# A change to a kernel

A Trainium2 kernel in Tile for eight cores. Each change is traced through the code before it is run; then its result is given, and at the end why.

## The inputs

From the reference program:

~~~python
D_MODEL = 1024
BATCH = 1
SEQ = 256
DEPTH = 2
N_META = 16
HEAD_DIM = 64
N_Q_HEADS = 8
N_KV_HEADS = 2
GROUP = N_Q_HEADS // N_KV_HEADS
ATTN_WIDTH = N_Q_HEADS * HEAD_DIM
KV_WIDTH = N_KV_HEADS * HEAD_DIM
WINDOW = 128
BLOCK = 128
CONV_CH = D_MODEL // 2
CONV_WIDTH = 31
N_BUCKETS = 32
MAX_DISTANCE = 128
D_FF = 2816
N_EXPERTS = 8
TOP_K = 2
D_EXPERT = 1408
N_DENSE = (DEPTH + 1) // 2
N_MOE = DEPTH // 2
ALPHA = (2 * DEPTH) ** 0.25
BETA = (8 * DEPTH) ** -0.25
LN_EPS = 1e-5
Q_END = ATTN_WIDTH
K_END = Q_END + KV_WIDTH
V_END = K_END + KV_WIDTH
GLU_END = V_END + 2 * CONV_CH
GA_END = GLU_END + D_MODEL
GC_END = GA_END + D_MODEL
IN_WIDTH = GC_END
kernel_name = "hybrid_swa_conformer_moe_deepnorm"
_drawn_inputs = setup_float32
def setup_float32(seed: int = 0) -> dict:
    key = jax.random.key(0)
    ks = iter(jax.random.split(key, 32))
    n = lambda shape, s: jax.random.normal(next(ks), shape, jnp.float32) * s
    D = D_MODEL
    return {
        "x": n((BATCH, SEQ, D), 1.0),
        "meta_tokens": n((N_META, D), 1.0),
        "emb_ln_g": 1.0 + n((D,), 0.02),
        "emb_ln_b": n((D,), 0.02),
        "rel_bias": n((N_BUCKETS, N_Q_HEADS), 0.5),
        "w_in": n((DEPTH, D, IN_WIDTH), D ** -0.5),
        "conv_dw": n((DEPTH, CONV_WIDTH, CONV_CH), CONV_WIDTH ** -0.5),
        "conv_b": n((DEPTH, CONV_CH), 0.02),
        "conv_ln_g": 1.0 + n((DEPTH, CONV_CH), 0.02),
        "conv_ln_b": n((DEPTH, CONV_CH), 0.02),
        "sinks": n((DEPTH, N_Q_HEADS), 0.5),
        "w_attn_proj": n((DEPTH, ATTN_WIDTH, D), ATTN_WIDTH ** -0.5),
        "w_conv_proj": n((DEPTH, CONV_CH, D), CONV_CH ** -0.5),
        "w_out": n((DEPTH, D, D), BETA * D ** -0.5),
        "ln1_g": 1.0 + n((DEPTH, D), 0.02),
        "ln1_b": n((DEPTH, D), 0.02),
        "ffn_w_gate": n((N_DENSE, D, D_FF), D ** -0.5),
        "ffn_w_up": n((N_DENSE, D, D_FF), D ** -0.5),
        "ffn_w_down": n((N_DENSE, D_FF, D), BETA * D_FF ** -0.5),
        "router": n((N_MOE, D, N_EXPERTS), D ** -0.5),
        "moe_w_gate": n((N_MOE, N_EXPERTS, D, D_EXPERT), D ** -0.5),
        "moe_w_up": n((N_MOE, N_EXPERTS, D, D_EXPERT), D ** -0.5),
        "moe_w_down": n((N_MOE, N_EXPERTS, D_EXPERT, D), BETA * D_EXPERT ** -0.5),
        "ln2_g": 1.0 + n((DEPTH, D), 0.02),
        "ln2_b": n((DEPTH, D), 0.02),
    }
def setup_float32(seed=0):
    import zlib
    import numpy as np
    out = dict(_drawn_inputs(seed))
    spreads = {}
    factors = {'conv_b': 4.655, 'conv_ln_g': 14.124, 'conv_ln_b': 14.635, 'sinks': 8.0, 'rel_bias': 2.727}
    for name, (base, spread) in spreads.items():
        noise = np.random.default_rng([zlib.crc32(name.encode()), seed]).standard_normal(out[name].shape)
        drawn = base * np.exp(spread * noise) if base else spread * noise
        out[name] = __import__('jax').numpy.asarray(drawn.astype(out[name].dtype))
    for name, factor in factors.items():
        out[name] = (out[name] * factor).astype(out[name].dtype)
    return out
def setup_inputs():
    return {k: jnp.asarray(v).astype(jnp.bfloat16) for k, v in setup_float32(0).items()}
~~~

## The kernel

This version passes the check below.

~~~python
import math
import ml_dtypes
import numpy as np
import concourse.bass as bass
from concourse import mybir
BF = mybir.dt.bfloat16
F32 = mybir.dt.float32
I32 = mybir.dt.int32
AF = mybir.ActivationFunctionType
OP = mybir.AluOpType
AX = mybir.AxisListType
G8 = [list(range(8))]
ALPHA = float((2 * 2) ** 0.25)
EPS = 1e-5
MASK = -30000.0
ORDER = ""
ALL = ("core_a", "core_b", "hbm")
def input_shard_spec():
    return {
        "rel_bias": (None, ALL),
        "conv_dw": (None, None, ALL),
        "conv_b": (None, ALL),
        "conv_ln_g": (None, ALL),
        "conv_ln_b": (None, ALL),
        "sinks": (None, ALL),
        "w_attn_proj": (None, None, ALL),
        "w_conv_proj": (None, None, ALL),
        "w_out": (None, ALL, None),
        "ffn_w_gate": (None, None, ALL),
        "ffn_w_up": (None, None, ALL),
        "ffn_w_down": (None, ALL, None),
        "moe_w_gate": (None, ALL, None, None),
        "moe_w_up": (None, ALL, None, None),
        "moe_w_down": (None, ALL, None, None),
    }
def _bucket(d):
    n = np.maximum(d, 0)
    nf = np.maximum(n, 1).astype(np.float32)
    large = 16 + (np.log(nf / np.float32(16)) / np.float32(np.log(128 / 16)) * 16).astype(np.int32)
    return np.where(n < 16, n, np.minimum(large, 31))
def _onehot():
    dists = [255 - np.arange(384), 271 - np.arange(272)]
    banded = [True, False]
    cols = []
    for d, banded_ in zip(dists, banded):
        m = np.zeros((33, len(d)), np.float32)
        b = _bucket(d)
        bad = ((d < 0) | (d >= 128)) if banded_ else np.zeros(len(d), bool)
        for i in range(len(d)):
            m[32 if bad[i] else b[i], i] = 1.0
        cols.append(m)
    return np.concatenate(cols, 1)
def kernel(tc, ins, outs):
    nc = tc.nc
    from contextlib import ExitStack
    with ExitStack() as es:
        cp = es.enter_context(tc.tile_pool(name="const", bufs=1))
        wp = es.enter_context(tc.tile_pool(name="wts", bufs=1))
        sp = es.enter_context(tc.tile_pool(name="work", bufs=1))
        gp = es.enter_context(tc.tile_pool(name="gath", bufs=1))
        pp = es.enter_context(tc.tile_pool(name="ps", bufs=4, space=bass.MemoryType.PSUM))
        dp = es.enter_context(tc.tile_pool(name="dram", bufs=1, space=bass.MemoryType.DRAM))
        _Kernel(nc, tc, ins, outs, cp, wp, sp, gp, pp, dp).run()
class _Kernel:
    def __init__(self, nc, tc, ins, outs, cp, wp, sp, gp, pp, dp):
        self.nc, self.tc, self.ins, self.outs = nc, tc, ins, outs
        self.cp, self.wp, self.sp, self.gp, self.pp, self.dp = cp, wp, sp, gp, pp, dp
        self.ncoll = 0
    def mm_ps(self, g):
        return self.pp.tile([128, 512], F32, tag=f"mm{g}", bufs=2, name="mm")
    def st_ps(self, g):
        return self.pp.tile([128, 512], F32, tag=f"st{g}", bufs=1, name="st")
    def tp_ps(self, g, n):
        return self.pp.tile([128, n], BF, tag=f"tp{g}", bufs=1, name="tp")
    def wk(self, g, shape, dt, name, tag=None):
        return self.sp.tile(shape, dt, name=name, tag=(tag or name) + str(g))
    def rsqrt(self, out, x, a, e, p=slice(0, 128)):
        self.rsqrt_seed(out, x, a, p)
        self.rsqrt_step(out, x, a, e)
    def rsqrt_seed(self, out, x, a, p=slice(0, 128)):
        nc = self.nc
        nc.scalar.activation(a, x.bitcast(I32), AF.Exp, scale=2 * self.seed_scale, bias=self.seedb[p, 0:1])
        nc.scalar.activation(out, x.bitcast(I32), AF.Exp, scale=self.seed_scale, bias=self.seedb[p, 1:2])
    def rsqrt_step(self, out, x, a, e):
        nc = self.nc
        nc.vector.tensor_tensor(e, a, x, OP.mult)
        nc.vector.scalar_tensor_tensor(a, e, -10.0 / 3.0, e, OP.add, OP.mult)
        nc.vector.scalar_tensor_tensor(out, a, 5.0, out, OP.add, OP.mult)
    def sig2(self, out, t, x):
        self.nc.vector.scalar_tensor_tensor(out, t, 1.0, x, OP.add, OP.mult)
    def coll(self, src, dst, inc_kw, feed=0):
        tc = self.tc
        self.ncoll += 1
        with tc.collective(
            replica_groups=G8, shared_outs=[dst], sems=1, stream=f"x{self.ncoll}"
        ) as cc:
            (r,) = cc.sems
            inc = cc.remote_dma_broadcast_einops(dst, src, remote_sem=r, **inc_kw)
            trig = cc.last_trigger
            cc.wait_inc(r, inc, acquire=[dst])
        while self.lazy and feed > 0:
            size, fn = self.lazy.pop(0)
            feed -= size
            d = fn()
            tc.add_manual_dep(
                d.ins, trig.ins.name,
                mybir.DependencyInfo(mybir.DependencyClass.Sync, mybir.DependencyReason.DATA),
                reason="weights behind the exchange",
            )
    def allgather(self, src, dims, dt, name, tag, feed):
        e = self.gp.tile([128, 8] + dims, dt, name=name, tag=tag)
        self.coll(src, e[:].rearrange("p r a b -> p r (a b)") if len(dims) == 2 else e[:],
                  dict(repeat="R p f -> S p R f"), feed)
        return e
    def interleave(self, gens):
        free = {}
        step = 0
        live = [[t, i, gen, None] for i, (t, gen) in enumerate(gens)]
        while live:
            ready = [e for e in live if e[1] == int(ORDER[step])] if step < len(ORDER) else [e for e in live if e[3] is None or e[3] in self.flags]
            e = min(ready, key=lambda e: (max(e[0], self.flags.get(e[3], 0.0)) + 1.5 * (e[1] == 1), e[1]))
            step += 1
            now = max(e[0], self.flags.get(e[3], 0.0))
            e[3] = None
            self.now = now
            try:
                spec = next(e[2])
            except StopIteration:
                live.remove(e)
                continue
            for eng, cost in spec:
                if eng == "W":
                    e[3] = cost
                elif eng == "F":
                    self.flags[cost] = now
                elif eng == "L":
                    now += cost
                else:
                    now = max(now, free.get(eng, 0.0)) + cost
                    free[eng] = now
                    now += 0.15
            e[0] = now
    def load_consts(self):
        nc, ins, cp, sp = self.nc, self.ins, self.cp, self.sp
        bf = ml_dtypes.bfloat16
        eye = np.eye(128, dtype=np.float32)
        i64 = np.concatenate([np.eye(64), np.eye(64)], 0).astype(np.float32)
        packed = np.concatenate([eye[::-1], i64], 1).astype(bf)
        idc = nc.inline_tensor(eye.astype(bf), name="id_const")
        pk = nc.inline_tensor(np.ascontiguousarray(packed), name="pk_const")
        oh = nc.inline_tensor(np.ascontiguousarray(_onehot().astype(bf)), name="oh_const")
        xa = sp.tile([128, 1024], BF, name="xa", tag="gt0")
        xm = sp.tile([16, 1024], BF, name="xm", tag="part0")
        xb = sp.tile([128, 1024], BF, name="xb", tag="gt1")
        self.xs = [xa, xm, xb]
        idt = cp.tile([128, 128], BF, name="idt")
        nc.scalar.preload_act_table_set("exp_and_others")
        rb = cp.tile([33, 1], BF, name="rb")
        nc.vector.memset(rb[:], MASK)
        ohs = sp.tile([33, 656], BF, name="ohs", tag="mact1")
        ve = cp.tile([16, 128], BF, name="ve")
        put = nc.sync.dma_start
        put(out=xa[:], in_=ins["x"][0, 0:128])
        put(out=xm[:], in_=ins["meta_tokens"][:, :])
        put(out=idt[:], in_=idc[:, :])
        put(out=rb[0:32, :], in_=ins["rel_bias"][:, :])
        put(out=ohs[:], in_=oh[:, :])
        put(out=ve[0:8, :], in_=ins["emb_ln_g"].rearrange("(k p) -> k p", p=128))
        put(out=ve[8:16, :], in_=ins["emb_ln_b"].rearrange("(k p) -> k p", p=128))
        put(out=xb[:], in_=ins["x"][0, 128:256])
        self.ident = idt[:]
        self.ve = ve
        small = nc.gpsimd.dma_start
        self.seed_scale = -0.5 * math.log(2.0) / 2**23
        self.seedb = cp.tile([128, 2], F32, name="seedb")
        nc.vector.memset(self.seedb[:, 0:1], math.log(2.0) * (127 - 0.043))
        nc.vector.memset(self.seedb[:, 1:2], 0.5 * math.log(2.0) * (127 - 0.043) + math.log(0.375))
        self.ones = cp.tile([128, 128], BF, name="ones")
        nc.vector.memset(self.ones[:], 1.0)
        self.avg = cp.tile([128, 128], BF, name="avg")
        nc.vector.memset(self.avg[:], 1.0 / 1024)
        self.cavg = cp.tile([128, 1], BF, name="cavg")
        nc.vector.memset(self.cavg[:], 1.0 / 512)
        self.pk = cp.tile([128, 192], BF, name="pk")
        small(out=self.pk[:], in_=pk[:, :])
        self.rev = self.pk[:, 0:128]
        self.i64 = self.pk[:, 128:192]
        dws = []
        for l in range(2):
            d = cp.tile([16, 128], BF, name=f"dwr{l}")
            nc.vector.memset(d[:], 0.0)
            dws.append(d)
        def dwload(l):
            small(out=dws[l][0:15, :], in_=ins["conv_dw"][l, 0:30].rearrange("(a b) c -> a (b c)", b=2))
            small(out=dws[l][15:16, 0:64], in_=ins["conv_dw"][l, 30:31])
        dwload(0)
        self.vt = cp.tile([96, 128], BF, name="vt")
        nc.vector.memset(self.vt[:], 0.0)
        self.snk = cp.tile([1, 2], BF, name="snk")
        def vecload():
            small(out=self.snk[:], in_=ins["sinks"].rearrange("a b -> b a"))
            row = 64
            for nm in ("conv_b", "conv_ln_g", "conv_ln_b"):
                small(out=self.vt[row:row + 2, 64:128], in_=ins[nm][:, :])
                row += 2
            row = 0
            for nm in ("ln1_g", "ln1_b", "ln2_g", "ln2_b"):
                small(out=self.vt[row:row + 16, :], in_=ins[nm].rearrange("l (k p) -> (l k) p", p=128))
                row += 16
            dwload(1)
        self.vecload = vecload
        self.consts2 = (dws, ohs, rb)
    def bias_vec(self):
        nc, cp = self.nc, self.cp
        dws, ohs, rb = self.consts2
        self.gvt = cp.tile([1, 656], BF, name="gv")
        self.gps = [self.st_ps(0), self.st_ps(1)]
        for (o, n), ps in zip(((0, 384), (384, 272)), self.gps):
            nc.tensor.matmul(ps[0:1, 0:n], lhsT=rb[:], rhs=ohs[:, o:o + n], start=True, stop=True)
    def bias_store(self):
        nc = self.nc
        self.hank = self.cp.tile([128, 400], BF, name="hank")
        for (o, n, w, d), ps in zip(((0, 384, 256, 0), (384, 272, 144, 256)), self.gps):
            nc.scalar.copy(self.gvt[:, o:o + n], ps[0:1, 0:n])
            base = self.gvt[0:1, o:o + n]
            src = bass.AP(tensor=base.tensor, offset=base.offset, ap=[base.ap[0], [1, 128], [1, w]])
            nc.scalar.dma_start(out=self.hank[:, d:d + w], in_=src)
    def bias_mats(self):
        nc, cp = self.nc, self.cp
        ps = self.st_ps(1)
        nc.tensor.matmul(ps[:, 0:400], lhsT=self.rev, rhs=self.hank[:], start=True, stop=True)
        self.bm = [cp.tile([128, 144], BF, name="bm0"), cp.tile([128, 272], BF, name="bm1")]
        nc.scalar.copy(self.bm[0][:, 0:16], ps[:, 384:400])
        nc.scalar.copy(self.bm[0][:, 16:144], ps[:, 128:256])
        nc.scalar.copy(self.bm[1][:, 0:16], ps[:, 256:272])
        nc.scalar.copy(self.bm[1][:, 16:272], ps[:, 0:256])
    def vec_consts(self):
        nc, cp = self.nc, self.cp
        ps = self.tp_ps(1, 96)
        nc.tensor.transpose(ps[:, 0:96], self.vt[:], self.ident[0:96, 0:96])
        self.vec = cp.tile([128, 96], F32, name="vec")
        nc.vector.tensor_copy(self.vec[:], ps[:, 0:96])
        self.cvh = cp.tile([128, 4], F32, name="cvh")
        nc.vector.tensor_scalar(self.cvh[:], self.vec[:, 66:70], 0.5, None, OP.mult)
        self.avec = cp.tile([128, 64], F32, name="avec")
        nc.vector.tensor_scalar(self.avec[:], self.vec[:, 0:64], ALPHA, None, OP.mult)
    def conv_consts(self, l):
        nc, cp = self.nc, self.cp
        dws, _, _ = self.consts2
        ps = self.tp_ps(1, 16)
        nc.tensor.transpose(ps[:, 0:16], dws[l][:], self.ident[0:16, 0:16])
        col = cp.tile([128, 16], F32, name=f"dwc{l}")
        nc.vector.tensor_scalar(col[:], ps[:, 0:16], 0.5, None, OP.mult)
        dg = cp.tile([128, 16, 64], BF, name=f"diag{l}")
        nc.gpsimd.tensor_tensor(
            dg[:],
            self.i64.unsqueeze(1).broadcast_to([128, 16, 64]),
            col[:].unsqueeze(2).broadcast_to([128, 16, 64]),
            OP.mult,
        )
        self.diag.append(dg)
    def load_weights(self):
        nc, tc, ins, wp = self.nc, self.tc, self.ins, self.wp
        pid = nc.sync.partition_id()
        kv = pid // 4
        self.win, self.wac, self.wo = [], [], []
        dma = nc.sync.dma_start
        self.lazy = []
        def later(size, out, in_):
            self.lazy.append((size, lambda: dma(out=out, in_=in_)))
        chain = []
        def now(size, out, in_):
            d = dma(out=out, in_=in_)
            if len(chain) >= 4:
                tc.add_manual_dep(
                    d.ins, chain[-4].ins.name,
                    mybir.DependencyInfo(mybir.DependencyClass.Sync, mybir.DependencyReason.DATA),
                    reason="short weight queue",
                )
            chain.append(d)
        def win(l, put):
            t = wp.tile([128, 8, 576], BF, name=f"win{l}")
            src = ins["w_in"][l].rearrange("(k p) f -> p k f", p=128)
            o = 0
            for st, n in ((pid * 64 + 768, 64), (pid * 64 + 1280, 64), (kv * 64 + 512, 64), (kv * 64 + 640, 64),
                          (pid * 64, 64), (pid * 128 + 1792, 128), (pid * 128 + 2816, 128)):
                put(n * 2 / 128 * 0.73, t[:, :, o:o + n], src[:, :, bass.ds(st, n)])
                o += n
            self.win.append(t)
        def proj(l, put):
            t = wp.tile([128, 8, 128], BF, name=f"wac{l}")
            put(0.73, t[0:64], ins["w_attn_proj"][l].rearrange("(r d) f -> d r f", d=64))
            put(0.73, t[64:128], ins["w_conv_proj"][l].rearrange("(r d) f -> d r f", d=64))
            self.wac.append(t)
            t = wp.tile([128, 1, 1024], BF, name=f"wo{l}")
            put(0.75, t[:, 0], ins["w_out"][l])
            self.wo.append(t)
        win(0, now)
        proj(0, now)
        self.fg = wp.tile([128, 8, 384], BF, name="fg")
        self.fu = wp.tile([128, 8, 384], BF, name="fu")
        self.fd = wp.tile([128, 3, 1024], BF, name="fd")
        for t, nm in ((self.fg, "ffn_w_gate"), (self.fu, "ffn_w_up")):
            nc.vector.memset(t[:, :, 352:384], 0.0)
            src = ins[nm][0].rearrange("(k p) f -> p k f", p=128)
            for k in (0, 4):
                now(1.09, t[:, k:k + 4, 0:352], src[:, k:k + 4])
        nc.vector.memset(self.fd[96:128, 2, :], 0.0)
        now(1.59, self.fd[:, 0:2, :], ins["ffn_w_down"][0, 0:256].rearrange("(k p) f -> p k f", p=128))
        now(0.6, self.fd[0:96, 2, :], ins["ffn_w_down"][0, 256:352])
        win(1, now)
        proj(1, later)
        self.rt = wp.tile([128, 8, 8], BF, name="rt")
        now(0.1, self.rt[:], ins["router"][0].rearrange("(k p) e -> p k e", p=128))
        self.mg = wp.tile([128, 8, 1408], BF, name="mg")
        self.mu = wp.tile([128, 8, 1408], BF, name="mu")
        self.md = wp.tile([128, 11, 1024], BF, name="md")
        for k in range(8):
            for t, nm in ((self.mg, "moe_w_gate"), (self.mu, "moe_w_up")):
                src = ins[nm][0, 0].rearrange("(k p) f -> p k f", p=128)
                later(1.09, t[:, k:k + 1], src[:, k:k + 1])
        src = ins["moe_w_down"][0, 0].rearrange("(k p) f -> p k f", p=128)
        for k in range(11):
            later(0.8, self.md[:, k:k + 1], src[:, k:k + 1])
    def startup(self):
        nc, gp, cp = self.nc, self.gp, self.cp
        xa, xm, xb = self.xs
        vps = self.tp_ps(1, 96)
        nc.tensor.transpose(vps[:, 0:16], self.ve[:], self.ident[0:16, 0:16])
        vec = self.vece = cp.tile([128, 16], F32, name="vece")
        for g, T in ((0, 144), (1, 128)):
            self.h[g] = gp.tile([128, 8, T], BF, name=f"hin{g}", tag=f"eQ{g}")
        mv = cp.tile([128, 2, 3], F32, name="mv")
        rs = cp.tile([128, 5, 3], F32, name="ers")
        nc.vector.memset(mv[:], 1.0)
        junk = self.wk(1, [128, 1024], BF, "junk", tag="part")
        bs = self.wk(0, [128, 2, 6], F32, "bs")
        def act_stats(x, n, i, what=(0, 1)):
            if 0 in what:
                nc.scalar.activation(junk[0:n], x[0:n], AF.Copy, scale=1.0 / 1024, accum_out=mv[0:n, 0, i:i + 1])
            if 1 in what:
                nc.scalar.activation(junk[0:n], x[0:n], AF.Square, scale=1.0 / 32, accum_out=rs[0:n, 3 if i < 2 else 4, i:i + 1])
        def xb_sum():
            act_stats(xb, 128, 2, (0,))
        def xb_sq():
            act_stats(xb, 128, 2, (1,))
        def var(n, i):
            nc.vector.tensor_tensor(rs[0:n, 2, i:i + 1], mv[0:n, 0, i:i + 1], mv[0:n, 0, i:i + 1], OP.mult)
            nc.vector.tensor_tensor(mv[0:n, 1, i:i + 1], rs[0:n, 3 if i < 2 else 4, i:i + 1], rs[0:n, 2, i:i + 1], OP.subtract)
        def norm(x, n, i):
            nc.vector.tensor_scalar(x[0:n, :], x[0:n, :], mv[0:n, 0, i:i + 1], rs[0:n, 1, i:i + 1], OP.subtract, OP.mult)
        def tp4(x, n, k, ps):
            for j in range(4):
                nc.tensor.transpose(ps[:, j * n:j * n + n], x[0:n, (k + j) * 128:(k + j + 1) * 128], self.ident[0:n, 0:n])
        def evac(g, c0, kk, ps, act):
            o = self.h[g][:, kk, c0:c0 + 128]
            src = ps[:, (kk % 4) * 128:(kk % 4) * 128 + 128]
            if act:
                nc.scalar.activation(o, src, AF.Identity, bias=vec[:, 8 + kk:9 + kk], scale=vec[:, kk:kk + 1])
            else:
                nc.vector.tensor_scalar(o, src, vec[:, kk:kk + 1], vec[:, 8 + kk:9 + kk], OP.mult, OP.add)
        mmt = lambda g: self.pp.tile([128, 512], BF, tag=f"mm{g}", bufs=2, name="mmt")
        act_stats(xm, 16, 1)
        self.bias_vec()
        for j in range(2):
            nc.vector.bn_stats(bs[:, j, :], xa[:, j * 512:(j + 1) * 512])
        nc.vector.bn_aggr(mv[:, :, 0], bs[:])
        nc.vector.tensor_copy(vec[:], vps[:, 0:16])
        var(16, 1)
        nc.vector.tensor_scalar(rs[:, 0, 0:2], mv[:, 1, 0:2], EPS, None, OP.add)
        self.rsqrt(rs[:, 1, 0:2], rs[:, 0, 0:2], rs[:, 2, 0:2], rs[:, 3, 0:2])
        self.bias_store()
        xb_sum()
        norm(xa, 128, 0)
        norm(xm, 16, 1)
        pa = [self.tp_ps(0, 512), mmt(0)]
        for i in range(2):
            tp4(xa, 128, 4 * i, pa[i])
        pm = mmt(0)
        for k in range(8):
            nc.tensor.transpose(pm[:, k * 16:k * 16 + 16], xm[0:16, k * 128:(k + 1) * 128], self.ident[0:16, 0:16])
        for k in range(4):
            evac(0, 16, k, pa[0], True)
        for k in range(4, 8):
            evac(0, 16, k, pa[1], False)
        xb_sq()
        hm = self.wk(0, [128, 8, 16], F32, "hm", tag="z")
        c = lambda i: vec[:, i:i + 8].unsqueeze(2).broadcast_to([128, 8, 16])
        nc.vector.tensor_tensor(hm[:], pm[:, 0:128].rearrange("p (k n) -> p k n", n=16), c(0), OP.mult)
        nc.vector.tensor_tensor(self.h[0][:, :, 0:16], hm[:], c(8), OP.add)
        self.conv_consts(0)
        var(128, 2)
        nc.vector.tensor_scalar(rs[:, 0, 2:3], mv[:, 1, 2:3], EPS, None, OP.add)
        self.rsqrt(rs[:, 1, 2:3], rs[:, 0, 2:3], rs[:, 2, 2:3], rs[:, 3, 2:3])
        norm(xb, 128, 2)
        self.vecload()
        def finish_b():
            pb = [self.tp_ps(1, 512), mmt(1)]
            for i in range(2):
                tp4(xb, 128, 4 * i, pb[i])
                yield (("P", 0.5),)
            for k in range(8):
                kk = (k % 2) * 4 + k // 2
                evac(1, 0, kk, pb[kk // 4], kk < 4)
                if k % 2:
                    yield (("D", 0.25),)
        self.finish_b = finish_b
    def own_embed(self, g):
        m = 18 if g == 0 else 16
        hs = self.gp.tile([128, 8, m], F32, name=f"hs0{g}", tag=f"hs{g}", bufs=2)
        for d0, w, base in (((2, 16, 16), (0, 2, 0)) if g == 0 else ((0, 16, 0),)):
            self.nc.vector.tensor_scalar(hs[:, :, d0:d0 + w], self.h[g][:, :, bass.ds(self.pidv * w + base, w)], ALPHA,
                                         None, OP.mult)
        self.hs[g] = hs
    def hk(self, l, g, k, real=False):
        h = self.h[g]
        if l == 0:
            return h[:, k, :]
        return h[:, :, k, 2:18] if (real and g == 0) else h[:, :, k, :]
    def own_ln(self, g, ps, scale, hs, n, gi, bi, name, last=False):
        nc, gp = self.nc, self.gp
        z = self.wk(g, [128, 8, n], F32, f"z{n}", tag="z")
        zb = self.wk(g, [128, 2, 8, n], BF, f"zb{n}", tag="zb2")
        nc.vector.scalar_tensor_tensor(z[:], ps.rearrange("p (k n) -> p k n", n=n), scale, hs, OP.mult, OP.add)
        nc.scalar.activation(zb[:, 1], z[:], AF.Square)
        nc.vector.tensor_copy(zb[:, 0], z[:])
        yield (("D", 0.5), ("A", 0.2))
        st = self.st_ps(g)
        sv = st[:, 0:2 * n].rearrange("p (a n) -> p a n", a=2)
        for k in range(8):
            nc.tensor.matmul(sv, lhsT=self.avg[:], rhs=zb[:, :, k, :], start=k == 0, stop=k == 7)
        yield (("P", 0.2),)
        q = self.wk(g, [128, 6, n], F32, f"lq{n}", tag="lq")
        m, m2, x, r, a, e = (q[:, i] for i in range(6))
        b = lambda v: v.unsqueeze(1).broadcast_to([128, 8, n])
        c = lambda v, i: v[:, i:i + 8].unsqueeze(2).broadcast_to([128, 8, n])
        nc.vector.tensor_copy(m, sv[:, 0])
        nc.vector.tensor_tensor(m2, m, m, OP.mult)
        nc.vector.scalar_tensor_tensor(x, sv[:, 1], EPS, m2, OP.add, OP.subtract)
        yield (("D", 0.6),)
        self.rsqrt_seed(r, x, a)
        nc.vector.tensor_tensor(z[:], z[:], b(m), OP.subtract)
        yield (("A", 0.4), ("D", 0.1))
        nc.vector.tensor_tensor(e, a, x, OP.mult)
        yield (("D", 0.2),)
        nc.vector.scalar_tensor_tensor(a, e, -10.0 / 3.0, e, OP.add, OP.mult)
        nc.vector.tensor_tensor(z[:], z[:], c(self.vec, gi), OP.mult)
        nc.vector.scalar_tensor_tensor(r, a, 5.0, r, OP.add, OP.mult)
        yield (("D", 0.4),)
        nc.vector.tensor_tensor(z[:], z[:], b(r), OP.mult)
        yield (("D", 0.3),)
        hb = self.wk(g, [128, 8, n], BF, f"hb{n}", tag="hb")
        nc.vector.tensor_tensor(hb[:], z[:], c(self.vec, bi), OP.add)
        yield (("D", 0.3),)
        self.ln_out = hb, z, (name, n, bi)
        self.ln_out = hb, z, (name, n, bi)
    def keep_h(self, g):
        _, z, (name, n, bi) = self.ln_res[g]
        hn = self.gp.tile([128, 8, n], F32, name=name, tag=f"hs{g}", bufs=2)
        self.nc.vector.scalar_tensor_tensor(
            hn[:], z[:], ALPHA, self.avec[:, bi:bi + 8].unsqueeze(2).broadcast_to([128, 8, n]), OP.mult, OP.add
        )
        self.hs[g] = hn
    def mixer(self, l, g):
        nc, sp, gp = self.nc, self.sp, self.gp
        S = self.S[l]
        W = self.win[l]
        T = 144 if g == 0 else 128
        t0 = 0 if g == 0 else 144
        off = 16 if (l == 1 and g == 0) else 0
        Tq = T - off
        mixed = l == 1 and g == 0
        inter = l == 0 and g == 0
        rj = lambda ap, j: ap.rearrange("p (r j) -> p r j", j=j)
        def nat(dst, d0, src):
            if not mixed:
                return [(dst[:, d0:d0 + T], src)]
            s = rj(src, 18)
            return [(rj(dst[:, d0 + 16:d0 + 144], 16), s[:, :, 2:18]), (rj(dst[:, d0:d0 + 16], 2), s[:, :, 0:2])]
        def proj(ps, c0, n, real=False):
            t = ps if l == 0 else rj(ps, 18 if (mixed and not real) else 16)
            for k in range(8):
                nc.tensor.matmul(t, lhsT=W[:, k, c0:c0 + n], rhs=self.hk(l, g, k, real), start=k == 0, stop=k == 7)
        pv, pk = self.mm_ps(g), self.mm_ps(g)
        proj(pv[:, 0:T], 0, 128)
        yield (("P", 1.0),)
        th = self.wk(g, [64, 144], F32, "th")
        nc.scalar.activation(th[:, 0:T], pv[64:128, 0:T], AF.Tanh, scale=0.5)
        X, kv, V = S["X"], S["kv"], S["V"]
        for (d, s), (_, t) in zip(nat(X[0:64], 30 + t0, pv[0:64, 0:T]), nat(X[0:64], 30 + t0, th[:, 0:T])):
            self.sig2(d, t, s)
        nc.scalar.copy(X[64:128, 29 + t0:29 + t0 + T], X[0:64, 30 + t0:30 + t0 + T])
        yield (("A", 0.3), ("D", 0.3), ("F", f"x{l}{g}"))
        proj(pk[:, 0:T], 128, 128)
        yield (("P", 0.5), ("W", f"x{l}0"))
        hi = slice(64, 128)
        c0 = t0 + off
        ps = self.mm_ps(g)
        for i in range(15):
            nc.tensor.matmul(ps[64:128, 0:Tq], lhsT=self.diag[l][:, i, :], rhs=X[:, 2 * i + c0:2 * i + c0 + Tq],
                             start=i == 0, stop=False)
        nc.tensor.matmul(ps[64:128, 0:Tq], lhsT=self.diag[l][0:64, 15, :], rhs=X[0:64, 30 + c0:30 + c0 + Tq],
                         start=False, stop=True)
        yield (("P", 1.9),)
        for d, s in nat(kv, t0, pk[:, 0:T]):
            nc.vector.tensor_copy(d, s)
        yield (("D", 0.2),)
        zc = self.wk(g, [128, 144], F32, "zc")
        cb = self.vec[hi, 64 + l:65 + l]
        zb = self.wk(g, [128, 2, 144], BF, "zb")
        nc.vector.tensor_scalar(zb[hi, 0, 0:Tq], ps[hi, 0:Tq], cb, None, OP.add)
        nc.scalar.activation(zb[hi, 1, 0:Tq], ps[hi, 0:Tq], AF.Square, bias=cb)
        nc.vector.tensor_scalar(zc[hi, 0:Tq], ps[hi, 0:Tq], cb, None, OP.add)
        yield (("D", 0.6), ("A", 0.3))
        pq = self.mm_ps(g)
        proj(pq[0:64, 0:Tq], 256, 64, True)
        yield (("P", 1.0),)
        ns = 2 if inter else 1
        st = self.st_ps(g)
        for a in range(2):
            nc.tensor.matmul(st[:, a * ns:a * ns + 1], lhsT=zb[hi, a, Tq - 128:Tq], rhs=self.cavg[hi, :], start=True, stop=True)
            if inter:
                nc.tensor.matmul(st[0:16, 2 * a + 1:2 * a + 2], lhsT=zb[hi, a, 0:16], rhs=self.cavg[hi, :], start=True, stop=True)
        if inter:
            sb = self.cst0
            nc.vector.tensor_copy(sb[:, 0:4:2], st[:, 0:4:2])
            nc.vector.tensor_copy(sb[0:16, 1:4:2], st[0:16, 1:4:2])
        else:
            sb = self.wk(g, [128, 2], F32, "cst")
            nc.vector.tensor_copy(sb[:], st[:, 0:2])
        sg = self.allgather(sb[:], [2 * ns], F32, f"sg{l}{g}", f"csg{g}", 1.5)
        self.flags[f"sg{l}{g}"] = self.now + 3.0
        yield (("P", 0.3), ("D", 0.1))
        tp = self.tp_ps(g, 128)
        vsrc = kv[hi, t0:t0 + T]
        if g == 0:
            nc.tensor.transpose(tp[0:16, 0:64], vsrc[:, 0:16], self.ident[hi, 64:128])
            nc.tensor.transpose(tp[:, 64:128], vsrc[:, 16:144], self.ident[hi, 64:128])
        else:
            nc.tensor.transpose(tp[:, 0:64], vsrc, self.ident[hi, 64:128])
        qT = self.wk(g, [64, 144], BF, "qT")
        nc.scalar.activation(qT[:, 0:Tq], pq[0:64, 0:Tq], AF.Copy, scale=0.125)
        if g == 0:
            nc.scalar.copy(V[0:16, 0, :], tp[0:16, 0:64])
            nc.scalar.copy(V[:, 1, :], tp[:, 64:128])
        else:
            nc.scalar.copy(V[:, 2, :], tp[:, 0:64])
        yield (("P", 0.3), ("A", 0.3), ("F", f"kv{l}{g}"), ("W", f"kv{l}0" if l or g else "bias"))
        send = self.wk(g, [128, 144], BF, "send")
        nk = 144 if g == 0 else 272
        real_dst, meta_dst = send[:, 0:128], None
        if inter:
            s3 = rj(send[:, :], 18)
            real_dst, meta_dst = s3[:, :, 2:18], s3[:, :, 0:2]
        tiles = [(16 - off if g == 0 else 0, 128, nk)]
        if inter:
            tiles.append((0, 16, 16))
        tail = [None]
        for q0, nq, nkk in tiles:
            sc = self.mm_ps(g)
            nc.tensor.matmul(sc[0:nq, 0:nkk], lhsT=qT[:, q0:q0 + nq], rhs=kv[0:64, 0:nkk], start=True, stop=False)
            bm = self.bm[g][:, 0:nkk] if nq == 128 else self.bm[0][:, 16:32]
            nc.tensor.matmul(sc[0:nq, 0:nkk], lhsT=self.ident[:, 0:nq], rhs=bm, start=False, stop=True)
            nc.tensor.matmul(sc[0:nq, nkk:nkk + 1], lhsT=self.ones[0:1, 0:nq], rhs=self.snk[:, l:l + 1], start=True, stop=True)
            yield (("P", 0.4),)
            nm = self.wk(g, [128, 1], F32, "nm")
            nc.vector.tensor_reduce(nm[0:nq], sc[0:nq, 0:nkk + 1], AX.X, OP.max, negate=True)
            P = self.wk(g, [128, 273], BF, "P")
            sm = self.wk(g, [128, 1], F32, "sm")
            yield (("D", 0.3),)
            nc.scalar.activation(P[0:nq, 0:nkk + 1], sc[0:nq, 0:nkk + 1], AF.Exp, bias=nm[0:nq], accum_out=sm[0:nq])
            yield (("A", 0.4),)
            nc.vector.reciprocal(sm[0:nq], sm[0:nq])
            nc.vector.tensor_scalar(P[0:nq, 0:nkk], P[0:nq, 0:nkk], sm[0:nq], None, OP.mult)
            yield (("D", 0.4),)
            chunks = [(0, 0, 16)]
            if nkk > 16:
                chunks.append((1, 16, 128))
            if nkk > 144:
                chunks.append((2, 144, 128))
            tp = self.tp_ps(g, 384)
            PT = self.wk(g, [128, 3, 128], BF, "PT")
            for c, o, n in chunks:
                nc.tensor.transpose(tp[0:n, c * 128:c * 128 + nq], P[0:nq, o:o + n], self.ident[0:nq, 0:nq])
            yield (("D", 0.4), ("P", 0.3))
            nc.vector.tensor_copy(PT[0:16, 0, 0:nq], tp[0:16, 0:nq])
            if len(chunks) > 1:
                nc.scalar.copy(PT[:, 1:len(chunks), :], tp[:, 128:128 * len(chunks)].rearrange("p (a b) -> p a b", b=128))
            yield (("D", 0.1), ("A", 0.3))
            po = self.st_ps(g)
            for i, (c, o, n) in enumerate(chunks):
                nc.tensor.matmul(po[0:64, 0:nq], lhsT=V[0:n, c, :], rhs=PT[0:n, c, 0:nq], start=i == 0,
                                 stop=i == len(chunks) - 1)
            yield (("A", 0.3), ("P", 0.3))
            if nq == 128:
                nc.scalar.copy(real_dst[0:64], rj(po[0:64, 0:128], 16) if inter else po[0:64, 0:128])
            else:
                nc.scalar.copy(meta_dst[0:64], rj(po[0:64, 0:16], 2))
            yield (("A", 0.3),)
        pg = self.mm_ps(g)
        for j in range(2):
            proj(pg[:, j * Tq:(j + 1) * Tq], 320 + 128 * j, 128, True)
            yield (("P", 0.5),)
        tg = self.wk(g, [128, 2, 144], F32, "tg")
        if inter:
            for j in range(2):
                t3, p1 = rj(tg[:, j, :], 18), pg[:, j * 144:(j + 1) * 144]
                nc.scalar.activation(t3[:, :, 2:18], rj(p1[:, 16:144], 16), AF.Tanh, scale=0.5)
                nc.scalar.activation(t3[:, :, 0:2], rj(p1[:, 0:16], 2), AF.Tanh, scale=0.5)
        else:
            nc.scalar.activation(tg[:, :, 0:Tq], pg[:, 0:2 * Tq].rearrange("p (a b) -> p a b", a=2), AF.Tanh, scale=0.5)
        yield (("A", 0.2),)
        if l == 0:
            self.own_embed(g)
        else:
            self.keep_h(g)
        yield (("D", 0.2), ("W", f"sg{l}{g}"))
        q = self.wk(g, [128, 7, ns], F32, f"cq{ns}", tag="cq")
        nc.vector.tensor_reduce(q[:, 0:2].rearrange("p a b -> p (a b)"), sg[:].rearrange("p r f -> p f r"), AX.X, OP.add)
        nc.vector.tensor_tensor(q[:, 2], q[:, 0], q[:, 0], OP.mult)
        nc.vector.scalar_tensor_tensor(q[:, 3], q[:, 1], EPS, q[:, 2], OP.add, OP.subtract)
        yield (("D", 0.5),)
        self.rsqrt_seed(q[:, 4], q[:, 3], q[:, 5])
        yield (("A", 0.4),)
        self.rsqrt_step(q[:, 4], q[:, 3], q[:, 5], q[:, 6])
        yield (("D", 0.6),)
        st = self.st_ps(g)
        for a, row in ((0, 0), (1, 4)):
            o = a * Tq
            nc.tensor.matmul(st[hi, o + Tq - 128:o + Tq], lhsT=q[:, row, 0:1].broadcast_to([128, 64]), rhs=self.identf[:],
                             start=True, stop=True)
            if inter:
                nc.tensor.matmul(st[hi, o:o + 16], lhsT=q[0:16, row, 1:2].broadcast_to([16, 64]),
                                 rhs=self.identf[0:16, 0:16], start=True, stop=True)
        yield (("P", 0.6),)
        m2 = self.wk(g, [128, 144], F32, "cm2")
        v = (hi, slice(0, Tq))
        nc.vector.tensor_tensor(zc[v], zc[v], st[hi, 0:Tq], OP.subtract)
        nc.vector.tensor_tensor(zc[v], zc[v], st[hi, Tq:2 * Tq], OP.mult)
        yield (("D", 0.6),)
        nc.scalar.activation(m2[v], zc[v], AF.Tanh, scale=self.cvh[hi, l:l + 1], bias=self.cvh[hi, 2 + l:3 + l])
        nc.vector.tensor_scalar(zc[v], zc[v], self.cvh[hi, l:l + 1], self.cvh[hi, 2 + l:3 + l], OP.mult, OP.add)
        yield (("D", 0.6), ("A", 0.4))
        if inter:
            for d, lo, n, j in ((real_dst, 16, 128, 16), (meta_dst, 0, 16, 2)):
                self.sig2(d[hi], rj(m2[hi, lo:lo + n], j), rj(zc[hi, lo:lo + n], j))
        else:
            self.sig2(send[v], m2[v], zc[v])
        e = self.allgather(send[:, 0:Tq], [Tq], BF, f"e2{l}{g}", f"eP{g}", 1.5)
        yield (("D", 0.3), ("L", 2.2))
        ya, yc = self.mm_ps(g), self.mm_ps(g)
        for r in range(8):
            nc.tensor.matmul(ya[:, 0:Tq], lhsT=self.wac[l][0:64, r, :], rhs=e[0:64, r, :], start=r == 0, stop=r == 7)
        yield (("P", 0.6),)
        for r in range(8):
            nc.tensor.matmul(yc[:, 0:Tq], lhsT=self.wac[l][64:128, r, :], rhs=e[64:128, r, :], start=r == 0, stop=r == 7)
        yield (("P", 1.2),)
        m1 = self.wk(g, [128, 144], F32, "m1")
        m3 = self.wk(g, [128, 144], F32, "m3")
        mix = self.wk(g, [128, 1, 144], BF, "mix")
        self.sig2(m1[:, 0:Tq], tg[:, 0, 0:Tq], ya[:, 0:Tq])
        yield (("D", 0.3),)
        self.sig2(m3[:, 0:Tq], tg[:, 1, 0:Tq], yc[:, 0:Tq])
        nc.vector.tensor_tensor(mix[:, 0, 0:Tq], m1[:, 0:Tq], m3[:, 0:Tq], OP.add)
        yield (("D", 0.8),)
        yield from self.down(l, g, mix[:, :, 0:Tq], self.wo[l], 1, Tq, f"e3{l}{g}")
        n = Tq // 8
        hs = self.hs[g]
        o = hs.shape[2] - n
        yield from self.own_ln(g, self.down_ps[g], 0.5, hs[:, :, o:o + n], n, 8 * l, 16 + 8 * l, f"h1{l}{g}")
        self.ln_res[g] = self.ln_out
        hb = self.ln_out[0]
        self.h[g] = self.allgather(hb[:].rearrange("p k n -> p (k n)"), [8, n], BF, f"e4{l}{g}", f"eR{g}", 1.5)
        yield (("L", 0.1),)
        if l == 1:
            if g == 0:
                self.rtf = self.cp.tile([128, 8, 8], F32, name="rtf")
                nc.scalar.copy(self.rtf[:], self.rt[:])
            yield from self.route(g, self.ln_out[1])
        self.keep_h(g)
        yield (("L", 2.2),)
    def down(self, l, g, act, wd, nb, T, name, scale=None):
        nc, gp = self.nc, self.gp
        n8 = T // 8
        part = self.wk(g, [128, 8, 8, n8], BF, f"part{T}", tag="part")
        pv = part[:].rearrange("p s k n -> p k s n")
        per = 512 // T
        for i, j0 in enumerate(range(0, 8, per)):
            n = min(per, 8 - j0)
            ps = self.mm_ps(g)
            for j in range(n):
                for b in range(nb):
                    nc.tensor.matmul(ps[:, j * T:(j + 1) * T], lhsT=wd[:, b, (j0 + j) * 128:(j0 + j + 1) * 128],
                                     rhs=act[:, b, :], start=b == 0, stop=b == nb - 1)
                if nb > 1:
                    yield (("P", 0.07 * nb),)
            src = ps[:, 0:n * T].rearrange("p (a s b) -> p a s b", s=8, b=n8)
            if scale is not None:
                nc.vector.tensor_tensor(pv[:, j0:j0 + n], src, scale, OP.mult)
            elif i % 2:
                nc.vector.tensor_copy(pv[:, j0:j0 + n], src)
            else:
                nc.scalar.copy(pv[:, j0:j0 + n], src)
            yield (("P", 0.07 * n * nb), ("A", 0.0))
        e = gp.tile([128, 8, T], BF, name=name, tag=f"eP{g}")
        self.coll(part[:].rearrange("p s k n -> p s (k n)"), e[:], dict(rearrange="R p S f -> S p R f"), 1.5)
        yield (("D", 0.6), ("L", 2.2))
        ps = self.mm_ps(g)
        for r in range(8):
            nc.tensor.matmul(ps[:, 0:T], lhsT=self.ident, rhs=e[:, r, :], start=r == 0, stop=r == 7)
        self.down_ps[g] = ps[:, 0:T]
        yield (("P", 0.7),)
    def after(self, l, g, n):
        yield from self.own_ln(g, self.down_ps[g], 1.0, self.hs[g][:], n, 32 + 8 * l, 48 + 8 * l, f"h2{l}{g}", l == 1)
        self.ln_res[g] = self.ln_out
        hb = self.ln_out[0]
        if l == 0:
            self.h[g] = self.allgather(hb[:].rearrange("p k n -> p (k n)"), [8, n], BF, f"e6{l}{g}", f"eQ{g}", 1.5)
            yield (("L", 2.2),)
        else:
            yield from self.store(g, hb)
    def ffn(self, g):
        nc = self.nc
        T = 144 if g == 0 else 128
        act = self.wk(g, [128, 3, T], BF, f"fact{T}", tag="fact")
        pg, pu = self.mm_ps(g), self.mm_ps(g)
        t = self.wk(g, [128, 3 * T], F32, f"ft{T}", tag="ft")
        for ps, w in ((pg, self.fg), (pu, self.fu)):
            for b in range(3):
                o = ps[:, b * T:(b + 1) * T].rearrange("p (r j) -> p r j", r=8)
                for k in range(8):
                    nc.tensor.matmul(o, lhsT=w[:, k, b * 128:(b + 1) * 128], rhs=self.h[g][:, :, k, :], start=k == 0,
                                     stop=k == 7)
                yield (("P", 0.5),)
            if ps is pg:
                nc.scalar.activation(t[:], pg[:, 0:3 * T], AF.Tanh, scale=0.5)
                yield (("A", 0.5),)
                self.sig2(t[:], t[:], pg[:, 0:3 * T])
                yield (("D", 0.5),)
        nc.vector.scalar_tensor_tensor(act[:].rearrange("p a b -> p (a b)"), t[:], 0.5, pu[:, 0:3 * T], OP.mult, OP.mult)
        yield (("D", 0.5),)
        yield from self.down(0, g, act, self.fd, 3, T, f"e50{g}")
        yield from self.after(0, g, T // 8)
    def route(self, g, z):
        nc, gp = self.nc, self.gp
        h = self.wk(g, [128, 8, 16], F32, "hf")
        nc.vector.tensor_tensor(h[:], z[:], self.vec[:, 24:32].unsqueeze(2).broadcast_to([128, 8, 16]), OP.add)
        ps = self.st_ps(g)
        for k in range(8):
            nc.tensor.matmul(ps[0:16, 0:8], lhsT=h[:, k, :], rhs=self.rtf[:, k, :], start=k == 0, stop=k == 7)
        q = self.wk(g, [16, 40], F32, "rq")
        yield (("D", 0.2), ("P", 0.2))
        lg, top, ex, cw, s = q[:, 0:8], q[:, 8:16], q[:, 16:24], q[:, 24:32], q[:, 32:40]
        nc.vector.tensor_copy(lg, ps[0:16, 0:8])
        nc.vector.max(top, lg)
        nc.vector.tensor_scalar(s[:, 0:1], top[:, 0:1], -1.0, None, OP.mult)
        yield (("D", 0.5),)
        nc.scalar.activation(ex, lg, AF.Exp, bias=s[:, 0:1])
        nc.scalar.activation(s[:, 1:2], top[:, 1:2], AF.Exp, bias=s[:, 0:1])
        yield (("A", 0.4),)
        nc.vector.tensor_scalar(s[:, 1:2], s[:, 1:2], 1.0, None, OP.add)
        nc.vector.reciprocal(s[:, 2:3], s[:, 1:2])
        nc.vector.scalar_tensor_tensor(cw, lg, top[:, 1:2], ex, OP.is_ge, OP.mult)
        nc.vector.tensor_scalar(cw, cw, s[:, 2:3], 0.5, OP.mult, OP.mult)
        cg = gp.tile([128, 8], F32, name=f"cg{g}")
        self.coll(cw, cg[:], dict(repeat="R p f -> S (R p) f"))
        self.cw[g] = cg
        yield (("D", 0.7),)
    def moe(self, g):
        nc = self.nc
        act = self.wk(g, [128, 11, 128], BF, "mact")
        crep = self.wk(g, [128, 128], F32, "crep")
        T = 128
        h = self.h[g]
        for b0 in range(0, 11, 4):
            n = min(4, 11 - b0)
            pg, pu = self.mm_ps(g), self.mm_ps(g)
            for ps, w in ((pg, self.mg), (pu, self.mu)):
                for b in range(n):
                    o = ps[:, b * T:(b + 1) * T].rearrange("p (r j) -> p r j", r=8)
                    for k in range(8):
                        nc.tensor.matmul(o, lhsT=w[:, k, (b0 + b) * 128:(b0 + b + 1) * 128],
                                         rhs=h[:, :, k, :], start=k == 0, stop=k == 7)
                    yield (("P", 0.45),)
                if ps is pg:
                    t = self.wk(g, [128, 512], F32, "gt")
                    nc.scalar.activation(t[:, 0:n * T], pg[:, 0:n * T], AF.Tanh, scale=0.5)
                    yield (("A", 0.5),)
                    self.sig2(t[:, 0:n * T], t[:, 0:n * T], pg[:, 0:n * T])
                    yield (("D", 0.5),)
            nc.vector.tensor_tensor(act[:, b0:b0 + n, :].rearrange("p a b -> p (a b)"), t[:, 0:n * T], pu[:, 0:n * T], OP.mult)
            yield (("D", 0.5),)
            if b0 == 0:
                mine = self.wk(g, [128, 1], F32, "mine")
                nc.vector.tensor_copy(mine[:], self.cw[g][:, bass.ds(self.pidv, 1)])
                st = self.st_ps(g)
                nc.tensor.matmul(st[:, 0:128], lhsT=mine[:].broadcast_to([128, 128]), rhs=self.identf[:], start=True,
                                 stop=True)
                yield (("D", 0.1), ("P", 0.4))
                nc.vector.tensor_copy(crep[:], st[:, 0:128])
                yield (("D", 0.2),)
        yield (("D", 0.6),)
        yield from self.down(1, g, act, self.md, 11, 128, f"e51{g}",
                             crep[:].rearrange("p (s b) -> p s b", s=8).unsqueeze(1).broadcast_to([128, 4, 8, 16]))
        yield from self.after(1, g, 16)
    def store(self, g, hb):
        nc, gp = self.nc, self.gp
        ps = self.tp_ps(g, 1024)
        for k in range(8):
            nc.tensor.transpose(ps[0:16, k * 128:(k + 1) * 128], hb[:, k, :], self.ident)
        yield (("P", 0.5),)
        o = self.wk(g, [16, 1024], BF, "o", tag="part")
        nc.vector.tensor_copy(o[:, 0:512], ps[0:16, 0:512])
        nc.scalar.copy(o[:, 512:1024], ps[0:16, 512:1024])
        e = gp.tile([128, 1024], BF, name=f"e6o{g}", tag=f"eQ{g}")
        self.coll(o[:], e[:], dict(repeat="R p f -> S (R p) f"))
        nc.sync.dma_start(out=self.outs[0][0, g * 128:(g + 1) * 128, :], in_=e[:])
        yield (("L", 2.0),)
    def group(self, g):
        if g == 1:
            yield from self.finish_b()
        yield from self.mixer(0, g)
        yield from self.ffn(g)
        yield from self.mixer(1, g)
        if g == 0:
            while self.lazy:
                self.lazy.pop(0)[1]()
        yield from self.moe(g)
    def consts(self):
        nc, cp = self.nc, self.cp
        self.vec_consts()
        yield (("P", 0.1), ("D", 0.3))
        yield (("L", 3.5),)
        self.bias_mats()
        yield (("P", 0.3), ("A", 0.7), ("F", "bias"))
        yield (("L", 4.0),)
        self.conv_consts(1)
        yield (("D", 0.1),)
    def run(self):
        nc, tc, cp, gp = self.nc, self.tc, self.cp, self.gp
        E = mybir.EngineType
        self.flags = {}
        self.now = 0.0
        self.diag = []
        self.h, self.hs, self.cw, self.ln_res, self.down_ps = ([None, None] for _ in range(5))
        with tc.manual_schedule(engines={E.PE, E.Activation, E.DVE}):
            self.load_consts()
            self.load_weights()
            self.pidv = nc.vector.partition_id()
            self.cst0 = cp.tile([128, 4], F32, name="cst0")
            nc.vector.memset(self.cst0[:], 0.0)
            self.S = []
            for l in range(2):
                self.S.append({
                    "X": gp.tile([128, 304], BF, name=f"X{l}"),
                    "kv": gp.tile([128, 272], BF, name=f"kv{l}"),
                    "V": gp.tile([128, 3, 64], BF, name=f"V{l}"),
                })
                nc.vector.memset(self.S[l]["X"][:, 0:30], 0.0)
            self.identf = cp.tile([128, 128], F32, name="identf")
            nc.gpsimd.tensor_copy(self.identf[:], self.ident)
            self.startup()
            self.interleave([(11.0, self.group(0)), (11.8, self.group(1)), (12.5, self.consts())])
~~~

## The check

Each version is built for the chip and then run in the instruction-level simulator with its race detector on. The run must end, and the outputs must be finite and agree with the reference within bounds. A version can fail by a data race, a semaphore race, a deadlock, NaN or inf, wrong values, a read of memory that it has not written, or a refusal by the build. The simulator fills memory that was never written with NaN and refuses most reads of bytes that still belong to an earlier tile. Tile gives a tile its slot at its first write; tiles of one tag take their slots in the order in which the code first writes them, while other ready work may be reordered; a deadlock over slots is found when the kernel is built. The race detector takes semaphore waits and drains, with what follows from them, as order. Queue order serves between TensorE's matmuls and transposes, except in the row-tile case below; on another engine it does not order a compute instruction's write after an earlier compute instruction's read, whatever the distance. It also counts as data races, when nothing orders them, two engines on one PSUM bank and 32-partition quadrant, reads included; two matmuls from different row tiles of one tiling mode into one bank and quadrant; and two Pool instructions in which different Q7 cores both read or both write the same 16 partitions, the cores being counted from each operand's start partition. A wait on an engine's compute instruction covers its earlier compute instructions. Most reads of SBUF or PSUM bytes last written under another tensor's name are refused, padding included.

## Change 1, to the kernel above

~~~diff
--- before.py
+++ after.py
@@ -13,7 +13,7 @@
 ALPHA = float((2 * 2) ** 0.25)
 EPS = 1e-5
 MASK = -30000.0
-ORDER = ""
+ORDER = "0001121212001000002110112000000000110000001110"
 ALL = ("core_a", "core_b", "hbm")
 def input_shard_spec():
     return {
@@ -222,6 +222,7 @@
         self.hank = self.cp.tile([128, 400], BF, name="hank")
         for (o, n, w, d), ps in zip(((0, 384, 256, 0), (384, 272, 144, 256)), self.gps):
             nc.scalar.copy(self.gvt[:, o:o + n], ps[0:1, 0:n])
+        for o, n, w, d in ((0, 384, 256, 0), (384, 272, 144, 256)):
             base = self.gvt[0:1, o:o + n]
             src = bass.AP(tensor=base.tensor, offset=base.offset, ap=[base.ap[0], [1, 128], [1, w]])
             nc.scalar.dma_start(out=self.hank[:, d:d + w], in_=src)
~~~

### Trace

1. Hunks in order.
 - Hunk 1: `ORDER` goes from empty to a 46-digit string. It forces the first 46 picks in `interleave`, and with them the traced order on PE, ACT and DVE. It touches the turnover of PSUM tags `tp1`, `st1`, `mm0`, `mm1`.
 - Hunk 2: in `bias_store` both `nc.scalar.copy` into `self.gvt` now precede both `nc.scalar.dma_start` into `self.hank`. Shapes and offsets are unchanged.

2. Hunk 2. The copies write gvt columns 0:384 and 384:656. The first DMA reads from column 0 with steps [1,128],[1,256], so its last element is 127+255=382. The second reads from 384 to 384+127+143=654. Each range lies inside bytes that its own copy wrote. `hank` columns 0:256 and 256:400 are both filled, and the later matmul reads `self.hank[:]`. Both PSUM sources come from `bias_vec`. Does moving a copy ahead of a DMA lose a dependency? No: the reads and writes are the same and remain tracked; `src` still uses `base.tensor`. This hunk closes.

3. Hunk 1, decoded by step:
 - 0-9: 0 0 0 1 1 2 1 2 1 2
 - 10-19: 0 0 1 0 0 0 0 0 2 1
 - 20-29: 1 0 1 1 2 0 0 0 0 0
 - 30-39: 0 0 0 0 1 1 0 0 0 0
 - 40-45: 0 0 1 1 1 0
 
 The forced branch `e[1] == int(ORDER[step])` ignores flags. Could a generator run out, leaving `min` an empty list? Digit 2 appears at steps 5, 7, 9, 18 and 24, five times, and `consts` yields five times. It is not exhausted; no empty list arises.

4. Are Python names set before use? `vec_consts` runs at step 5. `self.vec` is first used by group 0's sixth advance (`cb = self.vec[hi, ...]`) at step 13. `bias_mats` runs at step 9, and `self.bm` is first used by the tenth advance, at step 17. `conv_consts(1)` runs at step 24, while layer 1 comes far later. Group 1 reaches its mixer only at step 20, after X of group 0 was written at step 1. These close.

5. Slots of `tp1` (`bufs=1`). `finish_b` begins at step 3: `pb = [self.tp_ps(1, 512), mmt(1)]`. Step 3 transposes into pb[0], step 4 into pb[1]. Then step 5 traces `vec_consts`: `ps = self.tp_ps(1, 96)` and `nc.tensor.transpose(ps[:, 0:96], ...)`. That tile needs the one slot of `tp1`, so it waits until every reader of pb[0] has finished. The readers are `evac` with kk 0..3, all on ACT (`kk < 4`). The loop traces one of them per advance: kk0 at step 6, kk1 at step 8, kk2 at step 12, kk3 at step 19.

6. Does anything on ACT between kk1 and kk2 depend on that waiting transpose? Step 9 traces `bias_mats`: a PE matmul into `st_ps(1)`, then four `nc.scalar.copy` into bm. The engines PE, Activation and DVE are under `tc.manual_schedule`, so each follows its traced order. On PE the order is pb[0] transposes, pb[1] transposes, vec transpose, bias matmul. On ACT it is evac kk0, evac kk1, four bm copies, then evac kk2 at step 12 and kk3 at step 19.

7. Following the chain: the vec transpose waits for release of pb[0]; release needs ACT evac kk2 and kk3; those stand behind the bm copies; the copies wait for the bias matmul; the matmul stands behind the vec transpose on PE. The chain closes on itself. Could the allocation be served by another slot? `tp_ps` fixes `bufs=1` for this tag. Could DVE break it? DVE's `tensor_copy(self.vec...)` also waits for the transpose, and no DVE instruction can release pb[0].

8. Does the old order contain this cycle? With starts 11.8 plus the 1.5 penalty for group 1 against 12.5 for `consts`, `vec_consts` is chosen before `finish_b`; the slot is then turned over first. The 3.5 delay puts `bias_mats` after all the evacuations. The cycle is new.

9. Other tags. `st1`: gps[1] has its last read in `bias_store`, before `bias_mats` writes the next tile. `conv_consts(1)` at step 24 takes `tp1` after the vec tile and after kk3, with no extra cycle. No new operand or shape appears.

10. Weighing. Hunk 2 is harmless. The forced order puts a second `tp1` tile on PE while half of pb[0]'s ACT readers stand behind copies that need later PE work. With program order kept on the manually scheduled engines this is met on every schedule, at the build's slot check. The printed lines do not define `manual_schedule`, the one reservation: free reordering on ACT would escape. The forecast is a deadlock over the `tp1` slot.

Verdict before the run: it deadlocks (chance of passing: 12 in 100).

### Result

The version deadlocked.

~~~text
concourse.bass_interp.DeadlockException: Deadlock detected!
Tile e300_645 (needed by I-647, InstRemoteDMABroadcastHostgenTriggerAnt from kernel.py::94) is waiting for a slot of tag 'eP0' of pool 'gath' (bufs=1); all of that tag's slots are held by e200_584.
Tile e301_878 (needed by I-880, InstRemoteDMABroadcastHostgenTriggerAnt from kernel.py::94) is waiting for a slot of tag 'eP1' of pool 'gath' (bufs=1); all of that tag's slots are held by e201_759.
Tile tp_331 (needed by I-332, InstMatmult from kernel.py::241) is waiting for a slot of tag 'tp1' of pool 'ps' (bufs=1); all of that tag's slots are held by tp_321.
If the tiles on a line above must be live at the same time, raise bufs= for their tag or give some of them another tag.
Core 0, ins I-334, InstTensorCopy from kernel.py::243 deadlocked waiting for instruction I-332, InstMatmult from kernel.py::241 to complete in instruction I-334
Core 0, ins I-336, InstTensorScalarPtr from kernel.py::245 deadlocked waiting for instruction I-334, InstTensorCopy from kernel.py::243 to complete in instruction I-336
Core 0, ins I-338, InstTensorScalarPtr from kernel.py::247 deadlocked waiting for instruction I-334, InstTensorCopy from kernel.py::243 to complete in instruction I-338
Core 0, ins I-338, InstTensorScalarPtr from kernel.py::247 deadlocked waiting for instruction I-336, InstTensorScalarPtr from kernel.py::245 to start in instruction I-338
Core 0, ins I-340, InstTensorScalarPtr from kernel.py::362 deadlocked waiting for instruction I-338, InstTensorScalarPtr from kernel.py::247 to start in instruction I-340
Core 0, ins I-342, InstTensorScalarPtr from kernel.py::362 deadlocked waiting for instruction I-340, InstTensorScalarPtr from kernel.py::362 to start in instruction I-342
Core 0, ins I-344, InstMatmult from kernel.py::232 deadlocked waiting for instruction I-332, InstMatmult from kernel.py::241 to start in instruction I-344
[cut]
~~~

## Trying a fix

Steps 5 to 7 found it: `tp_331`, the I-332 transpose of `vec_consts`, waits for `tp1`, held by `tp_321`, which is `pb[0]`. The `eP0` and `eP1` lines follow from the stalled PE queue. The vector tile needs a slot whose release needs no later evacuation; `mm1` has one free.

~~~diff
--- before.py
+++ after.py
@@ -238,5 +238,5 @@
     def vec_consts(self):
         nc, cp = self.nc, self.cp
-        ps = self.tp_ps(1, 96)
+        ps = self.pp.tile([128, 96], BF, tag="mm1", bufs=2, name="mmv")
         nc.tensor.transpose(ps[:, 0:96], self.vt[:], self.ident[0:96, 0:96])
         self.vec = cp.tile([128, 96], F32, name="vec")
~~~

At step 5 `pb[1]` holds one `mm1` slot and the other is unused, so the transpose no longer waits for `pb[0]`. The bias matmul and its copies can then finish, and kk2 and kk3 follow. PSUM stays at eight banks. Group 1 takes `mm1` again at steps 20 and 23, after all readers are traced; `conv_consts(1)` follows kk3. The remaining risk is a second cycle or a race that the deadlock hid, which seems small. Chance of passing: 88 in 100.

The patched version passed the check.

The run confirms that moving the vector tile to the second `mm1` slot ends the deadlock with both hunks kept and that no fault hid behind it; the patched version was not run on a chip. The patch cures the fault for the check. It gives up one spare `mm1` slot until the `self.vec` copy has read it. Putting `vec_consts` ahead of `finish_b` in `ORDER` would be another place to mend. Hunk 2 passed together with hunk 1.

## Why change 1 failed

The rule is that manually scheduled engines keep their traced order and that a slot is freed only after its last reader, so a wait for a slot must not stand ahead of work that those readers need. It comes from `tc.manual_schedule` over PE, Activation and DVE together with `bufs=1` in `tp_ps`. With an empty `ORDER`, `consts` came first, 12.5 against 11.8 + 1.5 = 13.3, so the vector tile was released before `pb[0]` was written.

On a chip. The build stops while the instructions are being ordered, so no program exists and nothing reaches a chip.

The trace in hindsight. The cause was reached: steps 5 to 7 decided it, and the patched version, which keeps the forced order and changes only the slot, bears them out. The decoding of the 46 digits and the five picks of `consts` recount correctly. Step 6 rested on the unprinted meaning of `manual_schedule`, as step 10 admitted; the message's "to start" waits settle that doubt for PE and DVE, and the slot still held settles it for ACT.

In step 8, "The 3.5 delay puts `bias_mats` after all the evacuations" was never computed and is false: by the costs in `interleave`, `consts` is picked for `bias_mats` at 16.85, while group 1, with only its transposes traced, stands at 16.6 + 1.5 = 18.1, so every evacuation comes after `bias_mats`. It was not needed, since taking the vector tile before `pb[0]` already breaks the chain. No second fault was named, and the run showed none.

To carry over. When a change forces the traced order of generators that share a tag under a manual schedule, find each place where a new tile of the tag is first written while all its slots are held and readers of the old tile whose slot it needs are still to be traced. With one slot that is any live tile of the tag. Then check whether those readers, or anything they stand behind, need the waiting instruction or later work from its engine.
